# A change to a kernel

A Trainium2 kernel in raw Bass. Each change is traced through the code before it is run; then its result is given, and at the end why.

## The inputs

From the reference program:

~~~python
D_MODEL = 1024
BATCH = 1
SEQ = 256
DEPTH = 1
NSA_WIDTH = D_MODEL // 2
POOL_WIDTH = D_MODEL // 4
SGU_WIDTH = D_MODEL // 4
MIX_WIDTH = NSA_WIDTH + POOL_WIDTH + SGU_WIDTH
NSA_HEADS = 8
NSA_KV_GROUPS = 2
HEADS_PER_GROUP = NSA_HEADS // NSA_KV_GROUPS
HEAD_DIM = NSA_WIDTH // NSA_HEADS
KV_WIDTH = NSA_KV_GROUPS * HEAD_DIM
GATE_WIDTH = NSA_HEADS * 3
CMP_STRIDE = 16
CMP_LEN = 2 * CMP_STRIDE
CMP_HIDDEN = 2 * HEAD_DIM
SEL_BLOCK = 64
SEL_TOPK = 16
N_LOCAL_SEL = 2
SEL_RATIO = SEL_BLOCK // CMP_STRIDE
SEL_AGG = (1.0, 2.0, 2.0, 2.0, 1.0)
FORCE_SCORE = 1e9
WINDOW = 512
Q_BLOCK = 128
REL_BUCKETS = 32
REL_MAX_DIST = 1024
POOL_WINDOWS = (2, 4, 8, 16)
POOL_GROUPS = len(POOL_WINDOWS)
POOL_CH = POOL_WIDTH // POOL_GROUPS
SGU_GROUPS = 4
SGU_CH = SGU_WIDTH // SGU_GROUPS
SGU_CHUNK = 128
IN_WIDTHS = (NSA_WIDTH, KV_WIDTH, KV_WIDTH, KV_WIDTH, KV_WIDTH, KV_WIDTH, KV_WIDTH,
             GATE_WIDTH, POOL_WIDTH, SGU_WIDTH, SGU_WIDTH)
MEM_LEN = 256
def setup_inputs(seed=0):
    out = dict(first_inputs(seed))
    for name, value in second_inputs(seed + 1).items():
        if name != "x":
            out[name + "_2"] = value
    return out
def setup_inputs(seed=0):
    import zlib
    import numpy as np
    out = dict(_drawn_inputs(seed))
    spreads = {}
    factors = {'cmp_b1': 8.0,
     'cmp_b2': 8.0,
     'sgu_norm_b': 8.0,
     'conv_b': 6.864,
     'mlstm_head_norm_w_2': 7.432}
    for name, (base, spread) in spreads.items():
        noise = np.random.default_rng([zlib.crc32(name.encode()), seed]).standard_normal(out[name].shape)
        drawn = base * np.exp(spread * noise) if base else spread * noise
        out[name] = __import__('jax').numpy.asarray(drawn.astype(out[name].dtype))
    for name, factor in factors.items():
        out[name] = (out[name] * factor).astype(out[name].dtype)
    return out
~~~

## The kernel

This version passes the check below. Parts that the changes do not touch are left out, as marked.

~~~python
from contextlib import ExitStack
import concourse.bass as bass
from concourse import mybir
F32 = mybir.dt.float32
F32R = mybir.dt.float32r
ALU = mybir.AluOpType
ACT = mybir.ActivationFunctionType
AX = mybir.AxisListType
P = 128
S = 256
META = 16
T = META + S
D = 1024
KT = D // P
# ... lines 15 to 21 stand in the diff
LHEADS = 4
EPS = 1e-6
MASKED = -1.0e30
SLOTS = 4
AHEAD = SLOTS - 1
_LAYOUT = [("kc", 1), ("vc", 1), ("vsw", 2), ("ks", 1), ("kw", 1), ("cmp", 4), ("q", 4), ("gates", 1), ("sgu_v", 2), ("sgu_u", 2),
# ... lines 28 to 52 left out
NORM_X, NORM_MEM, NORM_MIX, NORM_X1, NORM_MEMOUT, NORM_X2, NORM_FFN, NORM_H0, NORM_H1, NORM_FINAL = range(10)
PRE_X, PRE_H1 = range(2)
RAW_X1, RAW_X2, RAW_H0, RAW_H1 = range(4)
ACT_MEM = 4
ACT_FFN = ACT_MEM + MEM_HEADS
ACT_CONV = ACT_FFN + FFN_TILES
# ... lines 59 to 65 stand in the diff
        self.eng, self.sem, self.count = eng, sem, 0
    def note(self, ins):
        ins.then_inc(self.sem, 1)
        self.count += 1
        return ins
    def wait(self):
        self.eng.wait_ge(self.sem, self.count)
    def link(self, ins):
        self.note(ins)
        self.wait()
def build(nc, weights, x_in, mem_in, meta_in, params, rel_bias, onehot, out, bias_rows):
    with ExitStack() as ctx:
        def sb(name, shape, dt=F32):
            return ctx.enter_context(nc.sbuf_tensor(name, shape, dt))
        def sem(name):
            return ctx.enter_context(nc.semaphore(name))
# ... lines 82 to 89 left out
        MH = sb("MH", [P, KT, S], F32R)
        ML = sb("ML", [P, KT, S], F32R)
# ... lines 92 to 94 left out
        ident = sb("ident", [P, P])
        ones_d = sb("ones_d", [P, P])
# ... lines 97 to 104 left out
        rb = sb("rb", [33, HEADS])
# ... lines 106 to 110 left out
        def ar(off, *dims):
            n = 1
            for d in dims:
                n *= d
            v = AR[:, off:off + n]
            if len(dims) == 1:
                return v
            if len(dims) == 2:
                return v.rearrange("p (a b) -> p a b", a=dims[0])
            if len(dims) == 3:
                return v.rearrange("p (a b c) -> p a b c", a=dims[0], b=dims[1])
            return v.rearrange("p (a b c d) -> p a b c d", a=dims[0], b=dims[1], c=dims[2])
        bias = ar(0, HEADS, S)
# ... lines 124 to 128 left out
        PcT = ar(4096, GROUPS, S)
        qT = ar(4608, 4, S)
        kT = ar(5632, 2, S)
        Vtok = ar(6144, 2, 2, P)
        VX = ar(6656, GROUPS, 4, HD)
        hc = ar(7168, GROUPS, 4, 32)
# ... lines 135 to 141 stand in the diff
        m16 = ar(8384, 16)
        s16 = ar(8400, 16)
        KTm = ar(8448, KT, S)
        VM = ar(0, KT, 2, P)
        hot = ar(10496, 512)
        vec = ar(11008, 512)
# ... lines 148 to 165 left out
        mem_raw = yv[:, 0:2048].rearrange("p (a b) -> p a b", a=KT)
# ... lines 167 to 206 left out
        SC = psum("scores", 1024)
        PTB = psum("turned", 1024)
        OB = [psum("outs0", 512), psum("outs1", 512)]
# ... lines 210 to 214 left out
        bias_stored, bias_loaded, out_stored = sem("bias_stored"), sem("bias_loaded"), sem("out_stored")
# ... lines 216 to 222 left out
        raw_hi, raw_lo, squared_rstd, u_tapped = sem("raw_hi"), sem("raw_lo"), sem("squared_rstd"), sem("u_tapped")
        c_conv, c_scaled = sem("c_conv"), sem("c_scaled")
        normed, normed_hi, normed_lo = sem("normed"), sem("normed_hi"), sem("normed_lo")
        mem_normed, mem_hi, mem_lo = sem("mem_normed"), sem("mem_hi"), sem("mem_lo")
        rstd_ready = sem("rstd_ready")
# ... lines 228 to 237 stand in the diff
        sgu_gated, mix_hi, mix_lo, kc_zero = sem("sgu_gated"), sem("mix_hi"), sem("mix_lo"), sem("kc_zero")
        gate_turned, gate_ready = sem("gate_turned"), sem("gate_ready")
        cs_ready, cs_shifted, cs_exp, cp_ready, cp_turned, cp_copied = (
            sem("cs_ready"), sem("cs_shifted"), sem("cs_exp"), sem("cp_ready"), sem("cp_turned"), sem("cp_copied"))
        scores, max_ready, exped, probs, turned, copied, outs = (
# ... lines 243 to 269 left out
        def raw_parts(lo):
            return (lambda k: XH[:, k, lo:T]), (lambda k: XL[:, k, lo:T])
        def l_in(part, lo):
            return lambda k: part[:, (8 + k) * T + lo:(9 + k) * T]
        def l_out(part, k):
            if k < 8:
                return (XH if part is AH else XL)[:, k, 0:S]
            return (MH if part is AH else ML)[:, k - 8, :]
        def ffn_hi(k):
            return a_hi(k) if k < 16 else MH[:, k - 16, :]
        def ffn_lo(k):
            return a_lo(k) if k < 16 else ML[:, k - 16, :]
        block = ctx.enter_context(nc.Block())
        @block.sync
        def _(sp):
            sp.dma_start(rb[0:32, :], rel_bias).then_inc(rel_loaded, 16)
            sp.dma_start(hot[0:33, :], onehot).then_inc(rel_loaded, 16)
# ... lines 287 to 294 left out
            sp.dma_start(mem_raw, mem_in).then_inc(mem_loaded, 16)
# ... lines 296 to 311 left out
        def _(pool):
            chain = Chain(pool, pool_steps)
            def sum_squares(ready, lo):
                ready(0)
                for m in range(1, KT - 1):
                    ready(m)
                    ins = nc.gpsimd.tensor_tensor(SS[:, lo:T], SQ[:, 0, lo:T] if m == 1 else SS[:, lo:T], SQ[:, m, lo:T], ALU.add)
# ... lines 319 to 321 left out
            def rest(pre, lo, h, l):
                for k in range(1, KT, 2):
                    pool.wait_ge(normed_hi, 8 * pre + k + 1)
                    nc.gpsimd.tensor_tensor(l(k), SQ[:, k, lo:T], h(k).bitcast(F32), ALU.subtract).then_inc(rest_pool, 1)
            nc.gpsimd.memset(ones_d[:, :], 1.0 / D).then_inc(consts_ready, 1)
            nc.gpsimd.memset(ones_h[:, :], 1.0 / 512).then_inc(consts_ready, 1)
            nc.gpsimd.memset(ones_1[:, :], 1.0).then_inc(consts_ready, 1)
            chain.link(nc.gpsimd.memset(ident[:, :], 0.0))
            chain.link(nc.gpsimd.memset(sel[:, :, :], 0.0))
            nc.gpsimd.affine_select(out=ident[:, :], in_=ident[:, :], compare_op=ALU.not_equal, fill=1.0, base=0,
                                    pattern=[[-1, P]], channel_multiplier=1).then_inc(consts_ready, 1)
            nc.gpsimd.affine_select(out=sel[:, :, :], in_=sel[:, :, :], compare_op=ALU.not_equal, fill=1.0, base=0,
                                    pattern=[[-1, LHEADS], [0, P]], channel_multiplier=1).then_inc(consts_ready, 1)
            pool.wait_ge(consts_ready, 7)
            pool.wait_ge(mem_loaded, 16)
            nc.gpsimd.tensor_tensor(KTm[:, :, :], mem_raw, mem_raw, ALU.mult).then_inc(mem_sq, 1)
            nc.gpsimd.memset(AR[:, 2048:3072], 0.0).then_inc(rf_zero, 1)
            rest(PRE_X, META, *raw_parts(META))
# ... lines 340 to 345 stand in the diff
                                    pattern=[[0, 4], [1, P]], channel_multiplier=-1).then_inc(sgu_masked, 1)
            pool.wait_ge(cmp_in, 1)
            nc.gpsimd.memset(AR[:, 3584:4096], 0.0).then_inc(pc_zero, 1)
            pool.wait_ge(bias_copied, 1)
            pool.dma_start(bias_rows, vec[0:HEADS, :]).then_inc(bias_stored, 16)
            pool.wait_ge(bias_stored, 16)
            pool.dma_start(bias, bass.AP(tensor=bias_rows.tensor, offset=bias_rows.offset + S - 127,
                                         ap=[[1, P], [512, HEADS], [1, S]])).then_inc(bias_loaded, 16)
            pool.wait_ge(mem_lo, 1)
# ... lines 355 to 358 left out
            chain.link(nc.gpsimd.tensor_tensor(wA[:, :, 1:T], pT[:, :, 1:T], pT[:, :, 0:T - 1], ALU.add))
            chain.link(nc.gpsimd.tensor_tensor(wB[:, :, 3:T], wA[:, :, 3:T], wA[:, :, 1:T - 2], ALU.add))
# ... lines 361 to 363 left out
            chain.link(nc.gpsimd.tensor_tensor(wA[:, 1, 7:T], wB[:, 1, 7:T], wB[:, 1, 3:T - 4], ALU.add))
            chain.link(nc.gpsimd.tensor_tensor(pd[0:64, 1, :], wA[0:64, 1, META:T], inv[0:64, 1, :], ALU.mult))
            chain.link(nc.gpsimd.tensor_tensor(wB[64:128, 1, 15:T], wA[64:128, 1, 15:T], wA[64:128, 1, 7:T - 8], ALU.add))
            chain.link(nc.gpsimd.tensor_tensor(pd[64:128, 1, :], wB[64:128, 1, META:T], inv[64:128, 1, :], ALU.mult))
            nc.gpsimd.tensor_tensor(pd, pd, pT[:, :, META:T], ALU.subtract).then_inc(pool_diff, 1)
            for update, name in enumerate(("w_out", "mo", "down")):
                if name == "down":
                    for p in range(FFN_TILES):
# ... lines 372 to 375 left out
                        nc.gpsimd.tensor_tensor(ffn_lo(p), Ft[:, p % 2, :], ffn_hi(p).bitcast(F32), ALU.subtract).then_inc(act_lo, 1)
# ... lines 377 to 379 left out
                for k in (POOL_FROM, POOL_FROM + 1):
                    chain.link(nc.gpsimd.tensor_tensor(Y[:, k, META:T], Y[:, k, META:T], rstd[:, META:T], ALU.mult))
                    nc.gpsimd.tensor_tensor(XR[:, k, META:T], XR[:, k, META:T], Y[:, k, META:T], ALU.add).then_inc(x_updated_pool, 1)
# ... lines 383 to 395 left out
        def _(act):
# ... lines 397 to 405 left out
            def take_root(e, w, lo, dst=root):
                nc.scalar.activation(small[:, 157:158], eps_col, ACT.Sqrt)
                act.wait_ge(stat_ready, e + 1)
                nc.scalar.activation(dst[:, lo:T], OB[1][:, 0:w], ACT.Sqrt, bias=eps_col).then_inc(root_ready, 1)
            def to_hi(pre, lo, dst, k):
                act.wait_ge(normed, 8 * pre + k + 1)
                nc.scalar.activation(dst(k), SQ[:, k, lo:T], ACT.Copy).then_inc(normed_hi, 1)
# ... lines 413 to 417 left out
            def raw_to_hi(lo, u, gain):
                dst = raw_parts(lo)[0]
                for k in range(KT):
                    wait_x(u, k)
                    nc.scalar.activation(dst(k), XR[:, k, lo:T], ACT.Copy, scale=col(gain, k)).then_inc(raw_hi, 1)
            def square_x(lo, update):
                for k in range(0, KT, 2):
                    wait_x(update, k + 1)
                    nc.scalar.activation(SQ[:, k:k + 2, lo:T], XR[:, k:k + 2, lo:T], ACT.Square).then_inc(sq_ready, 2)
# ... lines 427 to 443 left out
            nc.scalar.activation(vec[0:HEADS, :], OB[0][0:HEADS, :], ACT.Copy).then_inc(bias_copied, 1)
# ... lines 445 to 447 left out
            for g in range(GROUPS):
                src = acc(t)[g * HD:(g + 1) * HD, 0:S]
                chain.note(nc.scalar.activation(KC2[0:HD, 0, g, :], src, ACT.Copy))
                last = nc.scalar.activation(KC2[HD:P, 0, g, 0:S - 1], src[:, 1:S], ACT.Copy)
                if g == 0:
                    chain.note(last)
# ... lines 454 to 457 left out
            nc.scalar.activation(root_m[:, 0:S], PTB[:, 0:S], ACT.Sqrt, bias=eps_col).then_inc(root_ready, 1)
# ... lines 459 to 462 left out
            for j in range(4):
# ... lines 464 to 467 left out
                if j == 0:
                    act.wait_ge(cmp_hidden, 1)
                    nc.scalar.activation(hk, OB[1][:, 0:32], ACT.Gelu_apprx_tanh, bias=col("cmp_b1", 0)).then_inc(cmp_copied, 1)
                    act.wait_ge(hc_zero, 1)
                    for r in range(4):
                        nc.scalar.activation(hc[:, :, r, 0:NCMP], OB[0][:, 0:32].rearrange("p (g c) -> p g c", g=2)[:, :, 0:NCMP],
                                             ACT.Gelu_apprx_tanh, bias=col("cmp_b1", 1)).then_inc(cmp_copied, 1)
                if j == 2:
                    act.wait_ge(mem_normed, 1)
                    nc.scalar.activation(MH[:, :, :], mem_raw, ACT.Copy).then_inc(mem_hi, 1)
# ... lines 478 to 482 left out
            nc.scalar.activation(Sc[:, :, :, :], Sc[:, :, :, :], ACT.Exp).then_inc(cs_exp, 1)
            def out_hi(j):
                act.wait_ge(outs, j + 1)
                nc.scalar.activation(a_hi(j), OB[j % 2][:, 0:S], ACT.Copy).then_inc(act_hi, 1)
            def fill_act(h):
# ... lines 488 to 491 left out
                if h == 1:
# ... lines 493 to 497 left out
                    nc.scalar.activation(rs2, mv[:, :, 1], ACT.Sqrt, bias=eps_col).then_inc(sgu_root, 1)
                if h == 2:
                    act.wait_ge(mem_lo, 1)
# ... lines 501 to 504 left out
            for h in range(HEADS):
                n = CHUNK["sgu_v"] + 2 * h
                if h < HEADS - 1:
                    ahead(n)
                act.wait_ge(max_ready, h + 1)
                for b in range(4):
                    lo, w = (P * b, P) if b < 2 else (S * (b - 1), S)
                    last = nc.scalar.activation(Sx[:, lo:lo + w], Sx[:, lo:lo + w], ACT.Exp, bias=mx4[:, b:b + 1],
                                                accum_out=sm4[:, b:b + 1])
                    if b < 3:
                        chain.note(last)
                chain.wait()
                last.then_inc(exped, 1)
                if h < HEADS - 1:
# ... lines 519 to 521 left out
                if h == 0:
                    act.wait_ge(cp_turned, 1)
                    nc.scalar.activation(PcT[:, :, :], OB[0][:, 0:512].rearrange("p (g t) -> p g t", g=2),
                                         ACT.Copy).then_inc(cp_copied, 1)
                act.wait_ge(turned, h + 1)
                nc.scalar.activation(PTx[:, :, :], PTB[:, :].rearrange("p (b t) -> p b t", b=2)[:, :, 0:384],
# ... lines 528 to 558 left out
            def m_exp(h):
# ... lines 560 to 562 left out
                for b in range(2):
                    last = nc.scalar.activation(Em[:, h % 2, b, :], SC[:, (h % 2) * 512 + b * S:(h % 2) * 512 + (b + 1) * S],
                                                ACT.Exp, bias=small[:, 16 + 2 * h + b:17 + 2 * h + b],
# ... lines 566 to 569 left out
            def m_copy(h):
# ... lines 571 to 573 left out
                nc.scalar.activation(PTm[:, h % 2, :, :], PTB[:, (h % 2) * 512:(h % 2) * 512 + 512].rearrange("p (m t) -> p m t", m=2),
                                     ACT.Copy).then_inc(m_copied, 1)
            def m_hi(h):
                act.wait_ge(m_outs, h + 1)
                nc.scalar.activation(AH[:, 2 * h * S:(2 * h + 2) * S], OB[h % 2][:, :], ACT.Copy).then_inc(act_hi, 1)
# ... lines 579 to 609 left out
            def ffn_act(p, i, hidden):
                for v in range(2):
# ... lines 612 to 614 left out
                    nc.scalar.activation((Gt, Vt)[v][:, p % 2, :], Ut[:, v, :], ACT.Identity, bias=taps[:, p + 2 * i, 4 * v + 3:4 * v + 4],
# ... lines 616 to 664 left out
            for m in range(KT):
                ahead(CHUNK["lk"] + m)
                if m == 3:
                    wait_evacuated(act, TILE["lgates"])
                    nc.scalar.activation(gx[0:36, :], gx[0:36, :], ACT.Identity, bias=col("gate_b")[0:36]).then_inc(g_raw, 1)
# ... lines 670 to 672 left out
                    nc.scalar.activation(gl[32:36, :], ge[32:36, :], ACT.Ln, bias=ones_1[32:36, 0:1]).then_inc(g_ln, 1)
# ... lines 674 to 679 left out
            def decay(h):
# ... lines 681 to 685 left out
                chain.note(nc.scalar.activation(Dl[:, 0:S], PTB[:, 0:S], ACT.Exp, bias=acol[:, 1, h:h + 1]))
                chain.note(nc.scalar.activation(Dl[:, S:S + P], PTB[:, P:S], ACT.Exp, bias=acol[:, 2, h:h + 1]))
                chain.wait()
                nc.scalar.activation(Dl[0:META, 384:640], PTB[0:META, 0:S], ACT.Exp,
                                     bias=acol[0:META, 0, h:h + 1]).then_inc(l_decay, 1)
                if h:
                    act.wait_ge(l_hn, h)
                nc.scalar.activation(em, PTB[:, S:2 * S], ACT.Exp).then_inc(l_decay, 1)
# ... lines 694 to 705 left out
            for h in range(LHEADS):
# ... lines 707 to 718 left out
                nc.scalar.activation(lroot, PTB[:, 512:512 + S], ACT.Sqrt, bias=eps_col).then_inc(l_root, 1)
# ... lines 720 to 735 left out
        def _(pe):
            def stat(e, src, w, dst):
                for k in range(KT):
                    src(k)
                    last = nc.tensor.matmul(dst, ones_d[:, :], (SQ[:, k, T - w:T] if e != NORM_MEM else KTm[:, k, :]),
                                            start=(k == 0), stop=(k == KT - 1))
                last.then_inc(stat_ready, 1)
            def stat_x(e, count, w):
                stat(e, lambda k: pe.wait_ge(sq_ready, 8 * count + k + 1), w, OB[1][:, 0:w])
            def stat_sum(e, count, last_ready, w):
                pe.wait_ge(sum_ready, count)
                nc.tensor.matmul(OB[1][:, 0:w], ones_d[:, :], SS[:, T - w:T], start=True, stop=False)
                last_ready()
                nc.tensor.matmul(OB[1][:, 0:w], ones_d[:, :], SQ[:, KT - 1, T - w:T], start=False, stop=True).then_inc(stat_ready, 1)
            def stat_y(e, count, name):
                stat_sum(e, count, lambda: wait_evacuated(pe, TILE[name] + KT - 1), S)
            def keep_warm(products):
                for _ in range(products):
                    nc.tensor.matmul(OB[0][:, 0:P], ones_d[:, :], ident[:, :], start=True, stop=True)
            def begin(n, t, first, i=0):
                pe.wait_ge(lo_ready, n + 1 + 4 * i)
                if first and t >= 2:
                    pe.wait_ge(evacuated[t % 2], t // 2 + 2 * i)
            def chunk(n, t, xh, xl, w, i=0, k0=0, nk=KT, total=KT, ready=None, order=None):
                begin(n, t, k0 == 0, i)
                s = n % SLOTS
                order = order or range(k0, k0 + nk)
# ... lines 763 to 793 left out
            def xla(k):
                return XL[:, k, :]
            def pre_ready(pre):
                return lambda k: pe.wait_ge((normed_lo, rest_pool)[k % 2], 4 * pre + k // 2 + 1)
            pe.wait_ge(consts_ready, 7)
            keep_warm(WARM_START)
# ... lines 800 to 809 stand in the diff
            pair_tokens(CHUNK["vsw"], TILE["vsw"], xh, xl)
            chunk(CHUNK["ks"], TILE["ks"], xh, xl, S)
            chunk(CHUNK["kw"], TILE["kw"], xh, xl, S)
            pe.wait_ge(cmp_in, 2)
            for c in range(2):
                n, t = CHUNK["cmp"] + 2 * c, TILE["cmp"]
# ... lines 816 to 828 left out
            nc.tensor.transpose(OB[1][:, 0:32], ch[0:32, 0:P], ident[0:32, 0:32])
            nc.tensor.transpose(OB[0][:, 0:32], ch[32:64, P:S], ident[32:64, 32:64]).then_inc(cmp_hidden, 1)
# ... lines 831 to 834 left out
            for g in range(GROUPS):
                nc.tensor.matmul(OB[0][g * HD:(g + 1) * HD, 0:NCMP], w2[:, 0:HD], hk[:, g * 16:g * 16 + NCMP],
                                 start=True, stop=True)
            for g in range(GROUPS):
                last = nc.tensor.matmul(OB[0][:, 64 + g * HD:64 + (g + 1) * HD], hc[:, g, :, :].rearrange("p a b -> p (a b)"),
# ... lines 840 to 845 left out
            for j in range(4):
                wait_evacuated(pe, TILE["q"] + j)
                for b in range(2):
                    o = (b * 4 + j) * 32
                    last = nc.tensor.matmul(PTB[:, o:o + 32], qT[:, j, b * P:(b + 1) * P], kcmp[:, :, :].rearrange("p g c -> p (g c)"),
# ... lines 851 to 853 left out
            for b in range(2):
                last = nc.tensor.transpose(OB[1][:, b * 24:(b + 1) * 24], gT[0:24, b * P:(b + 1) * P], ident[0:24, 0:24])
# ... lines 856 to 867 left out
            def pool_products():
                pe.wait_ge(pool_diff, 1)
                pw = col("pool_w", 0, 128).rearrange("p (a b) -> p a b", a=2)
                for r in range(2):
                    t = TILE["pool_mix"] + r
                    pe.wait_ge(evacuated[t % 2], t // 2)
                    for j in range(2):
                        last = nc.tensor.matmul(acc(t)[r * HD:(r + 1) * HD, j * S:(j + 1) * S], pw[r * HD:(r + 1) * HD, j, :],
                                                pd[r * HD:(r + 1) * HD, j, :], start=True, stop=True)
                last.then_inc(pool_mixed, 1)
# ... lines 878 to 884 stand in the diff
                    pe.wait_ge(max_ready, h)
                q = qT[g * HD:(g + 1) * HD, j, :]
                for r in range(2):
                    k = kT[g * HD:(g + 1) * HD, r, :]
                    nc.tensor.matmul(SC[:, r * P:(r + 1) * P], q[:, 0:P], k[:, 0:P], start=True, stop=True)
                for r in range(2):
                    k = kT[g * HD:(g + 1) * HD, r, :]
                    last = nc.tensor.matmul(SC[:, 512 + r * S:512 + (r + 1) * S], q[:, P:S], k, start=True, stop=True)
                last.then_inc(scores, 1)
            def turn(h):
# ... lines 895 to 899 left out
                for r in range(2):
                    o = r * 512
                    nc.tensor.transpose(PTB[:, o:o + P], Sx[:, r * P:(r + 1) * P], ident[:, :])
                    nc.tensor.transpose(PTB[:, o + P:o + S], Sx[:, S + r * S:S + r * S + P], ident[:, :])
                    last = nc.tensor.transpose(PTB[:, o + S:o + S + P], Sx[:, S + r * S + P:S + (r + 1) * S], ident[:, :])
                last.then_inc(turned, 1)
            def pv(h):
# ... lines 907 to 912 left out
                o = OB[j % 2][g * HD:(g + 1) * HD, 0:S]
# ... lines 914 to 919 left out
            def mem_h(k):
                return MH[:, k, :]
            def mem_l(k):
                return ML[:, k, :]
            for h in range(HEADS):
                qk(h)
                if h == 0:
# ... lines 927 to 929 left out
                    for g in range(GROUPS):
                        for b in range(2):
                            last = nc.tensor.transpose(OB[0][:, g * S + b * P:g * S + (b + 1) * P],
                                                       Pc[:, b, g, :, :].rearrange("p a b -> p (a b)"), ident[:, :])
                    last.then_inc(cp_turned, 1)
                elif h < HEADS - 1:
                    name, c = (("sgu_u", 0), ("pool", 0), ("mk", 0), ("mk", 2), ("mk", 4), ("mk", 6))[h - 1]
                    x = (mem_h, mem_l) if name == "mk" else (xh, xl)
                    if h == 3:
                        pe.wait_ge(mem_lo, 1)
                    chunk(CHUNK[name] + c, TILE[name] + c, *x, S)
                    pv(h - 1)
                    chunk(CHUNK[name] + c + 1, TILE[name] + c + 1, *x, S)
# ... lines 943 to 950 stand in the diff
                    pe.wait_ge(act_lo, k + 1)
                else:
                    pe.wait_ge(mix_lo, k - 3)
            for m in range(KT):
                chunk(CHUNK["w_out"] + m, TILE["w_out"] + m, a_hi, a_lo, S, ready=mix_ready if m == 0 else None,
# ... lines 956 to 961 left out
            def m_qk(h):
# ... lines 963 to 966 left out
                for b in range(2):
                    for j in range(2):
                        last = nc.tensor.matmul(SC[:, (h % 2) * 512 + b * S:(h % 2) * 512 + (b + 1) * S],
# ... lines 970 to 972 left out
            def m_turn(h):
# ... lines 974 to 976 left out
                for m in range(2):
                    for b in range(2):
                        last = nc.tensor.transpose(PTB[:, (h % 2) * 512 + m * S + b * P:(h % 2) * 512 + m * S + (b + 1) * P],
                                                   Em[:, h % 2, b, m * P:(m + 1) * P], ident[:, :])
                last.then_inc(m_turned, 1)
            def m_pv(h):
# ... lines 983 to 987 left out
                for v in range(2):
                    for m in range(2):
                        last = nc.tensor.matmul(OB[h % 2][:, v * S:(v + 1) * S], VM[:, 2 * h + v, m, :], PTm[:, h % 2, m, :],
# ... lines 991 to 1019 left out
            keep_warm(WARM)
            def ffn_pe(i, first=False):
                for r in range(4):
                    chunk(CHUNK["up"] + r, TILE["up"] + r, xh, xl, S, i=i, ready=raw_ready(RAW_X2) if first and r == 0 else None)
                    if first and r == 0:
# ... lines 1025 to 1033 left out
            keep_warm(WARM)
            def conv_pe(i, first=False):
                for r in range(4):
                    chunk(CHUNK["conv_in"] + r, TILE["conv_in"] + r, xha, xla, T, i=i, ready=raw_ready(RAW_H0) if first and r == 0 else None)
                    if first and r == 0:
# ... lines 1039 to 1050 left out
            for s, (lo, w) in enumerate(((0, META), (META, P), (META + P, P))):
                last = nc.tensor.transpose(OB[0][0:w, 4 * s:4 * s + 4], gA[0:LHEADS, lo:lo + w], ident[0:LHEADS, 0:LHEADS])
# ... lines 1053 to 1055 left out
            def l_qk(h):
# ... lines 1057 to 1061 left out
                for j in range(2):
                    nc.tensor.matmul(SC[:, 0:S], lk[:, 2 * h + j, META:META + P], lq[:, 2 * h + j, :],
                                     start=(j == 0), stop=(j == 1))
                for j in range(2):
                    nc.tensor.matmul(SC[:, S:S + P], lk[:, 2 * h + j, META + P:T], lq[:, 2 * h + j, P:S],
                                     start=(j == 0), stop=(j == 1))
                for j in range(2):
                    last = nc.tensor.matmul(SC[0:META, 512:512 + S], lk[:, 2 * h + j, 0:META], lq[:, 2 * h + j, :],
                                            start=(j == 0), stop=(j == 1))
                last.then_inc(l_scores, 1)
            def l_bcast(h):
                if h:
                    pe.wait_ge(l_decay, 2 * h)
                nc.tensor.matmul(PTB[:, 0:S], sel[:, h, :], negM[:, META:T], start=True, stop=True)
                nc.tensor.matmul(PTB[:, S:2 * S], sel[:, h, :], negFM[:, META:T], start=True, stop=True).then_inc(l_rows, 1)
            def l_pv(h):
# ... lines 1078 to 1081 left out
                for s, w, p, lo in parts:
                    nc.tensor.matmul(PTB[:, 512 + lo:512 + S], ones_1[0:w, :], p, start=(s == 0), stop=(s == 2))
                for v in range(4):
                    o = OB[v // 2][:, (v % 2) * S:(v % 2 + 1) * S]
                    for s, w, p, lo in parts:
                        c = 512 * h + v * P
                        last = nc.tensor.matmul(o[:, lo:S], lv[0:w, s, c:c + P], p, start=(s == 0), stop=(s == 2))
                last.then_inc(l_num, 1)
            def v_turn(m):
# ... lines 1091 to 1095 left out
                o = OB[m % 2]
                nc.tensor.transpose(o[:, 0:P], lvT[:, m % 2, META:META + P], ident[:, :])
                nc.tensor.transpose(o[:, P:2 * P], lvT[:, m % 2, META + P:T], ident[:, :])
                nc.tensor.transpose(o[0:META, 2 * P:3 * P], lvT[:, m % 2, 0:META], ident[:, :]).then_inc(l_vturned, 1)
# ... lines 1100 to 1110 left out
            for h in range(LHEADS):
# ... lines 1112 to 1119 left out
                for v in range(4):
                    last = nc.tensor.matmul(PTB[:, 512:512 + S], ones_h[:, :], sqh[:, v, :], start=(v == 0), stop=(v == 3))
# ... lines 1122 to 1130 left out
        def _(dve):
            chain = Chain(dve, vec_steps)
            V = nc.vector
            def lo(n, i=0):
                dve.wait_ge(hi_ready, n + 1 + 4 * i)
                s = n % SLOTS
                V.tensor_tensor(w_lo[:, s, :], raw[:, s, :], w_hi[:, s, :].bitcast(F32), ALU.subtract).then_inc(lo_ready, 1)
            def ahead(n, i=0):
                if n + AHEAD < NCHUNKS:
                    lo(n + AHEAD, i)
# ... lines 1141 to 1144 left out
            def apply_norm(pre, gain, a, h, l, k):
# ... lines 1146 to 1149 left out
                if k >= 0 and k % 2 == 0:
                    dve.wait_ge(normed_hi, 8 * pre + k + 1)
                    V.tensor_tensor(l(k), SQ[:, k, a:T], h(k).bitcast(F32), ALU.subtract).then_inc(normed_lo, 1)
            def raw_rest(u, gain, a, k):
                dve.wait_ge(raw_hi, 8 * u + k + 1)
                V.scalar_tensor_tensor(out=XL[:, k, a:T], in0=XR[:, k, a:T], scalar=col(gain, k),
                                       in1=XH[:, k, a:T].bitcast(F32), op0=ALU.mult, op1=ALU.subtract).then_inc(raw_lo, 1)
            def post_norm(e, update, gain, a):
# ... lines 1158 to 1160 left out
                for k in range(0, POOL_FROM, 2):
                    chain.note(V.tensor_tensor(Y[:, k:k + 2, META:T], Y[:, k:k + 2, META:T],
                                               rstd[:, META:T].unsqueeze(1).to_broadcast([P, 2, S]), ALU.mult))
                    if k:
                        add(k - 2, update, scaled)
                add(POOL_FROM - 2, update, scaled)
                for k in range(KT):
                    raw_rest(update, gain, a, k)
            def add(k, update, scaled):
                dve.wait_ge(vec_steps, scaled + k // 2 + 1)
                V.tensor_tensor(XR[:, k:k + 2, META:T], XR[:, k:k + 2, META:T], Y[:, k:k + 2, META:T], ALU.add).then_inc(x_updated, 1)
            V.memset(rb[32:33, :], MASKED).then_inc(consts_ready, 1)
            V.memset(small[:, 158:159], EPS).then_inc(consts_ready, 1)
            lo(0)
# ... lines 1175 to 1178 left out
            lo(1)
            lo(2)
# ... lines 1181 to 1183 left out
            for g in range(GROUPS):
                src = acc(t)[g * HD:(g + 1) * HD, 0:S]
                chain.note(V.tensor_copy(KC2[0:HD, 1, g, :], src))
                last = V.tensor_copy(KC2[HD:P, 1, g, 0:S - 1], src[:, 1:S])
                if g == 0:
# ... lines 1189 to 1196 stand in the diff
            wait_evacuated(dve, TILE["vc"])
            chain.wait()
            pos = col("cmp_pos", 0, 32).rearrange("p (a b) -> p a b", a=2)
            for v in range(2):
                for g in range(GROUPS):
                    src = KC2[:, v, g, :].rearrange("p (c l) -> p l c", l=CSTRIDE)
                    for half in range(2):
                        ks = slice(8 * half, 8 * half + 8)
                        chain.note(V.tensor_tensor(RF[:, ks, v, g, 0:NCMP], src[:, 0:CSTRIDE:2, half:half + NCMP],
                                                   pos[:, v, ks].unsqueeze(2).to_broadcast([P, 8, NCMP]), ALU.add))
# ... lines 1207 to 1210 left out
            V.tensor_tensor(AL[:, 2048:3072], rf, AH[:, 2048:3072].bitcast(F32), ALU.subtract).then_inc(cmp_in, 1)
# ... lines 1212 to 1216 left out
            freed(V.tensor_copy(Vtok[:, :, :, :].rearrange("p r b c -> p b r c"),
                                acc(t)[:, :].rearrange("p (b r c) -> p b r c", b=2, r=2)), t)
            ahead(n + 1)
            for j, name in enumerate(("ks", "kw")):
                n, t = CHUNK[name], TILE[name]
# ... lines 1222 to 1229 stand in the diff
            ahead(n + 2)
            wait_chunk(dve, n + 3)
            freed(V.tensor_copy(ch[0:64, :], acc(t)[0:64, 0:S]), t)
            ahead(n + 3)
            for j in range(2):
                ahead(CHUNK["q"] + j)
            for k in range(KT):
                last = V.scalar_tensor_tensor(out=mem_raw[:, k, :], in0=mem_raw[:, k, :], scalar=col("g_mem_kv", k),
                                              in1=rstd_m[:, 0:S], op0=ALU.mult, op1=ALU.mult)
                if k < KT - 1:
                    chain.note(last)
# ... lines 1241 to 1245 left out
            for g in range(GROUPS):
                rows = slice(g * HD, (g + 1) * HD)
                chain.note(V.tensor_scalar(kcmp[rows, g, 0:NCMP], OB[0][rows, 0:NCMP], col("cmp_b2k")[rows], None, ALU.add))
            for g in range(GROUPS):
                chain.note(V.tensor_tensor(vcmp[:, g, :], OB[0][:, 64 + g * HD:64 + (g + 1) * HD], col("cmp_b2v", 0, 64), ALU.add))
            chain.wait()
            dve.wait_ge(vx_zero, 1)
            for j in range(4):
                last = V.tensor_copy(VX[32 * j:32 * j + 32, :, j, :], vcmp[32 * j:32 * j + 32, :, :])
                if j < 3:
                    chain.note(last)
            chain.wait()
            last.then_inc(cmp_kv, 2)
            ahead(CHUNK["q"] + 3)
            ahead(CHUNK["gates"])
            dve.wait_ge(gate_turned, 1)
# ... lines 1262 to 1273 stand in the diff
            chain.link(V.tensor_scalar(m16, m16, MASKED * 1e-10, None, ALU.max))
            V.tensor_tensor(sc, sc, m16.unsqueeze(2).to_broadcast([P, 16, NCMP]), ALU.subtract).then_inc(cs_shifted, 1)
            dve.wait_ge(cs_exp, 1)
            chain.link(V.tensor_reduce(s16, sc, AX.X, ALU.add))
            chain.link(V.tensor_scalar(s16, s16, 1.0, None, ALU.max))
# ... lines 1279 to 1282 left out
            dve.wait_ge(pc_zero, 1)
            for b in range(2):
                last = V.tensor_tensor(Pc[:, b, :, :, 0:NCMP].rearrange("p g j c -> p (g j) c"), Sc[:, b, :, :],
                                       s16[:, 8 * b:8 * b + 8].unsqueeze(2).to_broadcast([P, 8, NCMP]), ALU.mult)
# ... lines 1287 to 1289 left out
            def out_lo(j):
                dve.wait_ge(act_hi, j + 1)
                V.tensor_tensor(a_lo(j), OB[j % 2][:, 0:S], a_hi(j).bitcast(F32), ALU.subtract).then_inc(act_lo, 1)
            sbias = col("sgu_bias", 0, 256).rearrange("p (a b) -> p a b", a=2)
            def fill_dve(h):
                if h == 0:
                    wait_evacuated(dve, TILE["sgu_v"])
                    for b in range(2):
                        chain.note(V.bn_stats(stats[:, b, :], vg[:, b, :]))
                    chain.wait()
                    for b in range(2):
                        last = V.bn_aggr(mv[:, b, :], stats[:, b, :])
# ... lines 1302 to 1309 stand in the diff
                    for b in range(2):
                        chain.note(V.tensor_scalar(vn[:, b, :], vg[:, b, :], mv[:, b, 0:1], rs2[:, b:b + 1], ALU.subtract, ALU.mult))
                    chain.wait()
                    for gain, op in (("sgu_g", ALU.mult), ("sgu_b", ALU.add)):
                        last = V.tensor_tensor(vn[:, :, :], vn[:, :, :], col(gain, 0, 256).unsqueeze(1).to_broadcast([P, 2, 256]), op)
# ... lines 1315 to 1320 stand in the diff
                        wait_chunk(dve, n)
                        freed(V.tensor_copy(KTm[:, c, :], acc(t)[:, 0:S]), t)
                if h == HEADS - 1:
                    t = TILE["sgu_mix"]
                    dve.wait_ge(sgu_mixed, 1)
                    freed(V.tensor_tensor(vg[:, :, :].rearrange("p j (n t) -> p j n t", n=2),
                                          acc(t)[:, :].rearrange("p (j n t) -> p j n t", j=2, n=2),
                                          sbias.unsqueeze(2).to_broadcast([P, 2, 2, P]), ALU.add), t)
# ... lines 1329 to 1331 left out
                    for r in range(2):
                        t, rows = TILE["pool_mix"] + r, slice(r * HD, (r + 1) * HD)
                        for j in range(2):
                            last = V.tensor_scalar(t512[rows, j * S:(j + 1) * S], acc(t)[rows, j * S:(j + 1) * S],
                                                   col("pool_scale", j)[rows], None, ALU.mult)
                            if j == 0:
                                chain.note(last)
                        chain.wait()
                        freed(last, t)
            dve.wait_ge(bias_loaded, 16)
            for h in range(HEADS):
# ... lines 1343 to 1346 left out
                chain.note(V.tensor_tensor(Sx[:, 0:S].rearrange("p (r s) -> p r s", r=2), SC[:, 0:S].rearrange("p (r s) -> p r s", r=2),
                                           bias[:, h, 127::-1].unsqueeze(1).to_broadcast([P, 2, P]), ALU.add))
                chain.link(V.tensor_tensor(Sx[:, S:768].rearrange("p (r s) -> p r s", r=2), SC[:, 512:1024].rearrange("p (r s) -> p r s", r=2),
                                           bias[:, h, 255::-1].unsqueeze(1).to_broadcast([P, 2, S]), ALU.add))
                chain.note(V.tensor_reduce(mx4[:, 0:2], Sx[:, 0:S].rearrange("p (r s) -> p r s", r=2), AX.X, ALU.max, negate=True))
                last = V.tensor_reduce(mx4[:, 2:4], Sx[:, S:768].rearrange("p (r s) -> p r s", r=2), AX.X, ALU.max, negate=True)
                chain.wait()
# ... lines 1354 to 1359 stand in the diff
                chain.link(V.tensor_tensor(rc4.rearrange("p (b r) -> p b r", b=2), rc4.rearrange("p (b r) -> p b r", b=2),
                                           gtok[:, :, 3 * hh + 1:3 * hh + 3], ALU.mult))
                for b in range(4):
                    a, w = (P * b, P) if b < 2 else (S * (b - 1), S)
                    last = V.tensor_scalar(Sx[:, a:a + w], Sx[:, a:a + w], rc4[:, b:b + 1], None, ALU.mult)
                    if b < 3:
                        chain.note(last)
                chain.wait()
                last.then_inc(probs, 1)
                if h < HEADS - 1:
# ... lines 1370 to 1376 stand in the diff
            for j in range(2):
                dve.wait_ge(mix_hi, 3 + j)
                V.tensor_tensor(a_lo(6 + j), vg[:, j, :], a_hi(6 + j).bitcast(F32), ALU.subtract).then_inc(mix_lo, 1)
            out_lo(3)
            for m in range(KT):
                ahead(CHUNK["w_out"] + m)
# ... lines 1383 to 1387 left out
            def m_maximum(h):
                dve.wait_ge(m_scores, h + 1)
                V.tensor_reduce(small[:, 16 + 2 * h:18 + 2 * h], SC[:, (h % 2) * 512:(h % 2) * 512 + 512].rearrange("p (b m) -> p b m", b=2),
# ... lines 1391 to 1399 left out
            def m_lo(h):
                dve.wait_ge(act_hi, ACT_MEM + h + 1)
                V.tensor_tensor(AL[:, 2 * h * S:(2 * h + 2) * S], OB[h % 2][:, :], AH[:, 2 * h * S:(2 * h + 2) * S].bitcast(F32),
                                ALU.subtract).then_inc(act_lo, 1)
# ... lines 1404 to 1429 left out
            def ffn_dve(p, i, first=False):
                for v in range(2):
                    n, t = CHUNK["up"] + 2 * p + v, TILE["up"] + 2 * p + v
                    wait_chunk(dve, n, i)
                    if not first:
# ... lines 1435 to 1438 left out
                    elif not first:
                        ffn_taps(p - 1, 1, i)
                    ahead(n, i)
            def ffn_taps(p, v, i):
                dst = (Gt, Vt)[v][:, p % 2, :]
                dve.wait_ge(f_init, 2 * p + v + 1 + 4 * i)
                chain.link(V.scalar_tensor_tensor(out=dst[:, 1:S], in0=Ut[:, v, 0:S - 1], scalar=taps[:, p + 2 * i, 4 * v + 1:4 * v + 2],
                                                  in1=dst[:, 1:S], op0=ALU.mult, op1=ALU.add))
                V.scalar_tensor_tensor(out=dst[:, 2:S], in0=Ut[:, v, 0:S - 2], scalar=taps[:, p + 2 * i, 4 * v:4 * v + 1],
                                       in1=dst[:, 2:S], op0=ALU.mult, op1=ALU.add).then_inc(u_tapped, 1)
            ffn_dve(0, 0, first=True)
# ... lines 1450 to 1463 left out
            def conv_dve(i):
# ... lines 1465 to 1473 left out
                chain.link(V.scalar_tensor_tensor(out=Yc, in0=CX[:, 1:T + 1], scalar=ctaps[:, i, 1:2], in1=Yc, op0=ALU.mult, op1=ALU.add))
                V.scalar_tensor_tensor(out=Yc, in0=CX[:, 0:T], scalar=ctaps[:, i, 0:1], in1=Yc, op0=ALU.mult, op1=ALU.add).then_inc(c_conv, 1)
# ... lines 1476 to 1487 left out
                V.tensor_tensor(a_lo(i, T), Fc, a_hi(i, T).bitcast(F32), ALU.subtract).then_inc(act_lo, 1)
# ... lines 1489 to 1491 left out
            for m in range(KT):
# ... lines 1493 to 1495 left out
                freed(V.tensor_tensor(XR[:, m, :], acc(t)[:, 0:T], XR[:, m, :], ALU.add), t)
# ... lines 1497 to 1499 left out
            def lk_tiles(first, end):
                for m in range(first, end):
# ... lines 1502 to 1511 left out
            chain.note(V.memset(gone[0:LHEADS, :], 1.0))
            dve.wait_ge(g_raw, 1)
            chain.note(V.tensor_scalar(lf[32:36, :], gx[32:36, :], 0.0, None, ALU.min))
            chain.wait()
            dve.wait_ge(g_ln, 1)
            chain.link(V.tensor_tensor(lf[0:LHEADS, :], lf[32:36, :], gl[32:36, :], ALU.subtract))
            lk_tiles(5, 6)
            chain.link(V.tensor_tensor_scan(gF[0:LHEADS, :], gone[0:LHEADS, :], lf[0:LHEADS, :], 0.0, ALU.mult, ALU.add))
            V.tensor_tensor(gA[0:LHEADS, :], gx[0:LHEADS, :], gF[0:LHEADS, :], ALU.subtract).then_inc(g_rows, 1)
# ... lines 1521 to 1525 left out
            V.tensor_tensor(negFM, negM, gF[0:LHEADS, :], ALU.subtract).then_inc(g_rows, 1)
# ... lines 1527 to 1529 left out
            chain.note(V.tensor_copy(acol[0:META, 0, :], OB[0][0:META, 0:4]))
            last = V.tensor_copy(acol[:, 1:3, :], OB[0][:, 4:12].rearrange("p (a b) -> p a b", a=2))
# ... lines 1532 to 1535 left out
            def l_weights(h):
                dve.wait_ge(l_scores, h + 1)
                dve.wait_ge(l_masked, 2 * h + 2)
                V.tensor_tensor(Pl[:, 0:S], SC[:, 0:S], Dl[:, 0:S], ALU.mult).then_inc(l_probs, 1)
                V.tensor_tensor(Pl[:, S:S + P], SC[:, S:S + P], Dl[:, S:S + P], ALU.mult).then_inc(l_probs, 1)
                V.tensor_tensor(Pl[0:META, 384:640], SC[0:META, 512:512 + S], Dl[0:META, 384:640], ALU.mult).then_inc(l_probs, 1)
            def v_copy(m):
                dve.wait_ge(l_vturned, m + 1)
                o = OB[m % 2]
                c = slice(m * P, (m + 1) * P)
                chain.note(V.tensor_copy(lv[0:META, 2, c], o[0:META, 2 * P:3 * P]))
# ... lines 1547 to 1558 left out
            def l_lo(e):
                dve.wait_ge(act_hi, base_hi + e + 1)
                V.tensor_tensor(l_out(AL, e), hn[:, e % 4, :], l_out(AH, e).bitcast(F32), ALU.subtract).then_inc(act_lo, 1)
            for h in range(LHEADS):
# ... lines 1563 to 1567 left out
                chain.link(V.scalar_tensor_tensor(out=rden, in0=PTB[:, 512:512 + S], scalar=-1.0, in1=em, op0=ALU.mult, op1=ALU.max))
                chain.link(V.tensor_tensor(rden, PTB[:, 512:512 + S], rden, ALU.max))
                chain.link(V.reciprocal(rden, rden))
                for v in range(2):
                    last = V.tensor_tensor(hn[:, 2 * v:2 * v + 2, :], OB[v][:, :].rearrange("p (a b) -> p a b", a=2),
# ... lines 1573 to 1596 left out
            for m in range(KT):
# ... lines 1598 to 1601 left out
                freed(V.tensor_tensor(XR[:, m, META:T], acc(t)[:, 0:S], XR[:, m, META:T], ALU.add), t)
# ... lines 1603 to 1609 left out
def _pack_weights(np, a):
    ar = np.arange
# ... lines 1612 to 1644 left out
    lq, lk, lv, lo, lz, lg = np.split(a["mlstm_in_w_2"][0], [1024, 2048, 4096, 6144, 8192], axis=1)
    parts += [narrow(lg, np.concatenate([ar(4), ar(32, 36)]))] + lin(lk) + lin(lq) + lin(lv)
    o, z = lin(lo), lin(lz)
# ... lines 1648 to 1695 left out
def kernel(**inputs):
# ... lines 1697 to 1716 left out
    bias_rows = nc.dram_tensor("bias_rows", (HEADS, 512), F32, kind="Internal").ap()
# ... lines 1718 to 1720 left out
~~~

## The check

Each version is built for the chip and then run in the instruction-level simulator with its race detector on. The run must end, and the outputs must be finite and agree with the reference within bounds. A version can fail by a data race, a semaphore race, a deadlock, NaN or inf, wrong values, a read of memory that it has not written, or a refusal by the build. The simulator fills memory that was never written with NaN and refuses most reads of bytes that still belong to an earlier tile. The race detector takes semaphore waits and drains, with what follows from them, as order. Queue order serves between TensorE's matmuls and transposes, except in the row-tile case below; on another engine it does not order a compute instruction's write after an earlier compute instruction's read, whatever the distance. It also counts as data races, when nothing orders them, two engines on one PSUM bank and 32-partition quadrant, reads included; two matmuls from different row tiles of one tiling mode into one bank and quadrant; and two Pool instructions in which different Q7 cores both read or both write the same 16 partitions, the cores being counted from each operand's start partition. A wait on an engine's compute instruction covers its earlier compute instructions. Most reads of SBUF or PSUM bytes last written under another tensor's name are refused, padding included.

## Change 1, to the kernel above

~~~diff
--- before.py
+++ after.py
@@ -15,7 +15,7 @@
 HEADS, GROUPS, HD = 8, 2, 64
 NCMP = 15
 CSTRIDE = 16
-CMP_BIASES = NCMP + P // CSTRIDE
+CMP_FIRST = P // CSTRIDE - 1
 FFN_TILES = 22
 E_TILES = 16
 MEM_HEADS = 4
@@ -59,7 +59,7 @@
 ACT_LSTM = ACT_CONV + E_TILES
 SQ_H1, SQ_FINAL = 32, 40
 WARM = 28
-WARM_START = 10
+WARM_START, WARM_X = 10, 12
 POOL_FROM = 6
 class Chain:
     def __init__(self, eng, sem):
@@ -135,7 +135,6 @@
         hk = ar(7424, 32)
         kcmp = ar(12064, GROUPS, 16)
         vcmp = ar(7472, GROUPS, HD)
-        cb = ar(7600, CMP_BIASES, HEADS)
         Sc = ar(7840, 2, HEADS, NCMP)
         gT = ar(8080, S)
         gtok = ar(8336, 2, 24)
@@ -228,10 +227,9 @@
         y_ready, x_updated = sem("y_ready"), sem("x_updated")
         act_ready, act_hi, act_lo = sem("act_ready"), sem("act_hi"), sem("act_lo")
         bias_vec, bias_copied = sem("bias_vec"), sem("bias_copied")
-        cmp_bias = sem("cmp_bias")
         cmp_in = sem("cmp_in")
         cmp_out, cmp_kv = sem("cmp_out"), sem("cmp_kv")
-        cb_copied, pc_zero, hc_zero, vx_zero = sem("cb_copied"), sem("pc_zero"), sem("hc_zero"), sem("vx_zero")
+        pc_zero, hc_zero, vx_zero, sc_masked = sem("pc_zero"), sem("hc_zero"), sem("vx_zero"), sem("sc_masked")
         sgu_var, sgu_root, sgu_normed, sgu_mixed, sgu_biased = (
             sem("sgu_var"), sem("sgu_root"), sem("sgu_normed"), sem("sgu_mixed"), sem("sgu_biased"))
         pool_padded, pool_diff, pool_mixed, pool_scaled = sem("pool_padded"), sem("pool_diff"), sem("pool_mixed"), sem("pool_scaled")
@@ -340,6 +338,7 @@
             nc.gpsimd.memset(hc[:, :, :, :], 0.0).then_inc(hc_zero, 1)
             nc.gpsimd.memset(VX[:, :, :, :], 0.0).then_inc(vx_zero, 1)
             nc.gpsimd.memset(kcmp[:, :, :], 0.0).then_inc(kc_zero, 1)
+            nc.gpsimd.memset(Sc[:, 0, :, CMP_FIRST:NCMP], MASKED).then_inc(sc_masked, 1)
             pool.wait_ge(params_loaded, 16)
             sw = col("sgu_w", 0, 512).rearrange("p (h t) -> p h t", h=4)
             nc.gpsimd.affine_select(out=sw, in_=sw, compare_op=ALU.is_ge, fill=0.0, base=0,
@@ -800,10 +799,7 @@
             stat_x(NORM_X, 0, S)
             pe.wait_ge(rel_loaded, 32)
             nc.tensor.matmul(OB[0][0:HEADS, :], rb[:, :], hot[0:33, :], start=True, stop=True).then_inc(bias_vec, 1)
-            for i in range(CMP_BIASES):
-                lo = S - 31 - CSTRIDE * (NCMP - 1) + CSTRIDE * i
-                last = nc.tensor.matmul(SC[:, i * HEADS:(i + 1) * HEADS], hot[0:33, lo:lo + P], rb[:, :], start=True, stop=True)
-            last.then_inc(cmp_bias, 1)
+            keep_warm(WARM_X)
             chunk(CHUNK["kc"], TILE["kc"], xh, xl, S, ready=pre_ready(PRE_X))
             chunk(CHUNK["vc"], TILE["vc"], xh, xl, S)
             stat(NORM_MEM, lambda k: pe.wait_ge(mem_sq, 1), S, PTB[:, 0:S])
@@ -878,7 +874,6 @@
             def qk(h):
                 j, g = h // 2, h % 2
                 if h == 0:
-                    pe.wait_ge(cb_copied, 1)
                     wait_evacuated(pe, TILE["kw"])
                     wait_evacuated(pe, TILE["q"] + 3)
                 else:
@@ -943,8 +938,8 @@
                 else:
                     sgu_products()
                     pv(h - 1)
-                    pool_products()
                 turn(h)
+            pool_products()
             pv(HEADS - 1)
             def mix_ready(k):
                 if k < 4:
@@ -1189,8 +1184,6 @@
                     chain.note(last)
             freed(last, t)
             ahead(n)
-            dve.wait_ge(cmp_bias, 1)
-            V.tensor_copy(cb[:, :, :].rearrange("p a b -> p (a b)"), SC[:, 0:CMP_BIASES * HEADS]).then_inc(cb_copied, 1)
             dve.wait_ge(rf_zero, 1)
             dve.wait_ge(params_loaded, 16)
             wait_evacuated(dve, TILE["kc"])
@@ -1222,8 +1215,6 @@
                 wait_chunk(dve, n)
                 freed(V.tensor_copy(kT[:, j, :], acc(t)[:, 0:S]), t)
                 ahead(n)
-            dve.wait_ge(cmp_bias, 1)
-            V.tensor_copy(cb[:, :, :].rearrange("p a b -> p (a b)"), SC[:, 0:CMP_BIASES * HEADS]).then_inc(cb_copied, 1)
             n, t = CHUNK["cmp"], TILE["cmp"]
             ahead(n)
             ahead(n + 1)
@@ -1262,12 +1253,14 @@
             chain.link(V.tensor_scalar(gtok[:, :, :], OB[1][:, 0:48].rearrange("p (a b) -> p a b", a=2), 1.0, None, ALU.add))
             chain.link(V.reciprocal(gtok[:, :, :], gtok[:, :, :]))
             dve.wait_ge(cs_ready, 1)
+            dve.wait_ge(bias_loaded, 16)
+            dve.wait_ge(sc_masked, 1)
             for b in range(2):
-                first = NCMP - 1 + b * P // CSTRIDE
+                blocks = CMP_FIRST + b * (P // CSTRIDE)
                 for g in range(GROUPS):
-                    chain.note(V.tensor_tensor(Sc[:, b, 4 * g:4 * g + 4, :],
-                                               PTB[:, b * P:(b + 1) * P].rearrange("p (j g c) -> p j g c", j=4, g=2)[:, :, g, 0:NCMP],
-                                               cb[:, first::-1, g:HEADS:2][:, 0:NCMP, :].rearrange("p c h -> p h c"), ALU.add))
+                    chain.note(V.tensor_tensor(Sc[:, b, 4 * g:4 * g + 4, 0:blocks],
+                                               PTB[:, b * P:(b + 1) * P].rearrange("p (j g c) -> p j g c", j=4, g=2)[:, :, g, 0:blocks],
+                                               bias[:, g:HEADS:2, CSTRIDE * (blocks - 1)::-CSTRIDE], ALU.add))
             chain.wait()
             sc = Sc[:, :, :, :].rearrange("p b h c -> p (b h) c")
             chain.link(V.tensor_reduce(m16, sc, AX.X, ALU.max))
@@ -1302,8 +1295,6 @@
                         if b == 0:
                             chain.link(last)
                     last.then_inc(sgu_var, 1)
-                    dve.wait_ge(mem_hi, 1)
-                    V.tensor_tensor(ML[:, :, :], mem_raw, MH[:, :, :].bitcast(F32), ALU.subtract).then_inc(mem_lo, 1)
                 if h == 2:
                     dve.wait_ge(sgu_root, 1)
                     chain.link(V.reciprocal(rs2, rs2))
@@ -1315,6 +1306,10 @@
                         if op == ALU.mult:
                             chain.link(last)
                     last.then_inc(sgu_normed, 1)
+            def fill_late(h):
+                if h == 1:
+                    dve.wait_ge(mem_hi, 1)
+                    V.tensor_tensor(ML[:, :, :], mem_raw, MH[:, :, :].bitcast(F32), ALU.subtract).then_inc(mem_lo, 1)
                 if 3 <= h < HEADS - 1:
                     for c in range(2 * (h - 3), 2 * (h - 3) + 2):
                         n, t = CHUNK["mk"] + c, TILE["mk"] + c
@@ -1354,6 +1349,8 @@
                 last.then_inc(max_ready, 1)
                 if h < HEADS - 1:
                     ahead(n)
+                if h:
+                    fill_dve(h - 1)
                 dve.wait_ge(exped, h + 1)
                 chain.link(V.reciprocal(rc4, sm4))
                 hh = 4 * (h % 2) + h // 2
@@ -1370,7 +1367,7 @@
                     ahead(n + 1)
                 if h >= 2 and h % 2 == 0:
                     out_lo(h // 2 - 1)
-                fill_dve(h)
+                fill_late(h)
             for j in range(2):
                 dve.wait_ge(mix_hi, 1 + j)
                 V.tensor_tensor(a_lo(4 + j), t512[:, j * S:(j + 1) * S], a_hi(4 + j).bitcast(F32), ALU.subtract).then_inc(mix_lo, 1)
~~~

### Trace

1. Hunks in the diff's order, no judgement.
- `CMP_BIASES` (23) goes; `CMP_FIRST = 128 // 16 - 1 = 7` arrives.
- `WARM_X = 12` is added.
- `cb` (AR 7600 to 7783) goes, as do `cmp_bias` and `cb_copied`; `sc_masked` arrives.
- Pool: new memset of `Sc[:, 0, :, 7:15]` with MASKED, incrementing `sc_masked`.
- PE start: the 23 matmuls into `SC` go; `keep_warm(WARM_X)` stands after the `bias_vec` matmul.
- `qk(0)` loses its wait on `cb_copied`.
- `pool_products()` moves behind the last `turn(h)`, ahead of `pv(7)`.
- DVE: both `cb` copies and their `cmp_bias` waits go.
- DVE: compressed scores add slices of `bias`, after waits on `bias_loaded` and `sc_masked`, for 7 or 15 blocks.
- DVE: `fill_dve` is split; `fill_dve(h - 1)` runs after `max_ready`, `fill_late(h)` at the end of the trip.

2. Does the new `bias` slice pick the same values as `cb`? Formerly `lo = 256 - 31 - 224 + 16i = 1 + 16i`, read at i = 14 + 8b - c, which gives row element 225 + 128b - 16c + p. The DMA gives `bias[p, h, s] = row[h, 129 + p + s]`. The new s starts at `16 * (blocks - 1)` and steps by -16. For b=0, blocks=7: s = 96, 80, ..., 0, seven values, element 225 - 16c + p. For b=1, blocks=15: s = 224, ..., 0, fifteen values, element 353 - 16c + p. Middle trip b=1, c=7: s=112, element 241 + p, against the old 225 + 128 - 112 + p = 241 + p. The values agree. Shapes are [P, 4, 7] or [P, 4, 15] on all three operands, with one PSUM input and one SBUF input on DVE.

3. Is the hole at b=0, c from 7 to 14, filled soundly? The first left-out block has element 113 + p, at most 240. Scores use element 256 + p - key, so every element below 256 is a future key and masked. The memset writes MASKED under the AR name in partitions 0 to 127, columns 7 to 14 of each head; the DVE adds cover 0 to 6. Together they write all 15. Rows with no visible block have a maximum near -1e30, clamped to -1e20; the exponent is then hugely negative, exp gives 0, and the sum is clamped to 1. No inf arises. `Sc` spans AR 7840 to 8079, clear of `vcmp` (ends at 7599) and `gT` (starts at 8080). The new wait on `sc_masked` covers the Pool write.

4. Can the earlier `bias_loaded` wait deadlock? Pool reaches its bias DMAs after `cmp_in` 1, which DVE raises ahead of the AL[2048:3072] subtraction, and `bias_copied`, which ACT raises before its KC2 copies. Both precede this DVE wait, and Pool's printed waits before the load need nothing after it. The load then completes and the wait passes at 16. The later wait at 16 is only redundant.

5. What does `keep_warm(WARM_X)` write beside its neighbours? The function runs `nc.tensor.matmul(OB[0][:, 0:P], ones_d[:, :], ident[:, :], start=True, stop=True)`. That is columns 0 to 127 of the `outs0` bank, all 128 partitions. The instruction immediately before it is `nc.tensor.matmul(OB[0][0:HEADS, :], rb[:, :], hot[0:33, :], ...).then_inc(bias_vec, 1)`, which writes partitions 0 to 7, columns 0 to 511, of the same bank. Its consumer is ACT: `nc.scalar.activation(vec[0:HEADS, :], OB[0][0:HEADS, :], ACT.Copy).then_inc(bias_copied, 1)`.

6. Is there an order between that ACT read and the twelve matmuls? PE has no wait between the increment of `bias_vec` and `keep_warm`; nothing makes it wait for `bias_copied`. Trip 1 of `keep_warm` can start as soon as the bias matmul is issued; trips 6 and 12 touch the same bytes. ACT is released at `bias_vec` 1, so its read of bank `outs0`, quadrant 0, may overlap all twelve writes. The Trainium skill's PSUM page says a TensorE write and a ScalarE read on one bank and quadrant collide, with no arbitration. The bytes overlap as well: partitions 0 to 7, columns 0 to 127.

7. Could the old code hide the same hazard? The removed matmuls wrote `SC`, another PSUM tensor, and `chunk` writes `acc(t)`. The earlier `keep_warm(WARM_START)` precedes the bias matmul on PE and so falls before its value. The hazard is therefore new. Could ACT be ordered behind `keep_warm` by a hidden wait in lines 427 to 442? Those lines are left out. Such an order would remove the race but leave `vec` columns 0 to 127 holding ones_d times ident, 1/1024. Bias elements start at 129, so those columns would go unread by the bias load. The printed lines show only `bias_vec` as the matching signal; the copy also precedes ACT's KC2 copies, which consume the first projections. No printed line orders ACT behind the warm-up.

8. Correcting the value consequence: the lowest element the bias load reads is 129 + 0 + 0 = 129, beyond column 127. A clobbered range alone would thus be harmless; the conflict itself remains, on overlapping bytes and on the bank.

9. `qk(0)` loses only a guard on the `SC` read by the removed copies; no such reader remains before it. That closes with the removal.

10. The split of fills: DVE trips h=1 to 7 call `fill_dve(0)` to `fill_dve(6)`. The `if h == HEADS - 1` block sits below `def fill_late`, so it runs at `fill_late(7)`. `mem_lo` comes from `fill_late(1)`, before PE's wait at h=3. `sgu_normed` comes from `fill_dve(2)` in trip 3, before PE's `sgu_products` at h=7. ACT's fill bodies are partly left out; no cycle shows.

11. `pool_products` after `turn(7)`: that turn needs `probs` 8, which DVE raises before `fill_late(7)`. DVE then evacuates `sgu_mix` on `sgu_mixed`, already issued in PE's trip 7, and waits for the pool products. PE's `evacuated` waits are met in that order. No cycle.

12. Weighing: the bias arithmetic, mask, early load wait and moved fills hold on the printed lines. The unordered pair is PE's `keep_warm(WARM_X)` writes to `OB[0][:, 0:128]` against ACT's read of `OB[0][0:8, :]`. It stands on every schedule for a detector that goes by waits, and it comes early in the run. The expected failure is a data race on that PSUM bank.

Verdict before the run: it fails with a data race (chance of passing: 5 in 100).

### Result

The version failed with a data race.

~~~text
PsumBankConflict: PSUM bank conflict (core 0): Activation READ(outs0) and the earlier PE WRITE(outs0) both use PSUM bank 6, partitions 0-31, and nothing orders them: the earlier instruction is PE instruction #31 and engine Activation is only synchronized with PE instructions through #19.
Prior Instruction I-2268 :  PE Matmult out=[dt.float32@outs0_set:[[512, 128], [1, 128]]] in=[dt.float32@ident_set:[[128, 128], [1, 128]], dt.float32@ones_d_set:[[128, 128], [1, 128]]] start_tensor_calc=True stop_tensor_calc=True tile_size=(128, 128) tile_position=(0, 0) 
Current Instruction I-505 : ACT Activation wait:S[bias_vec]>=1 out=[dt.float32@AR_set+11008:[[12200, 8], [1, 512]]] in=[dt.float32@outs0_set:[[512, 8], [1, 512]], 0, 1, 0] func=ActivationFunctionType.Copy  update:S[bias_copied]++1
~~~

## Trying a fix

Steps 5 and 6 found this. Ten warm-up, eight statistic and one bias product make PE #19, which `bias_vec` covers; the twelve `WARM_X` products end at #31. The repair puts them under that signal: issued before the bias product, they need no wait for `bias_copied`.

~~~diff
--- before.py
+++ after.py
@@ -798,7 +798,7 @@
             keep_warm(WARM_START)
             stat_x(NORM_X, 0, S)
+            keep_warm(WARM_X)
             pe.wait_ge(rel_loaded, 32)
             nc.tensor.matmul(OB[0][0:HEADS, :], rb[:, :], hot[0:33, :], start=True, stop=True).then_inc(bias_vec, 1)
-            keep_warm(WARM_X)
             chunk(CHUNK["kc"], TILE["kc"], xh, xl, S, ready=pre_ready(PRE_X))
             chunk(CHUNK["vc"], TILE["vc"], xh, xl, S)
~~~

ACT's wait for `bias_vec` 1 now covers all twelve warm-up writes, and the bias product overwrites their columns with `start=True` in queue order, so `vec` receives bias values. No count changes and no wait is added. The remaining risk is a second fault behind the first, in the split fills, the moved `pool_products()` or the `Sc` memset, where some partner lines are left out. The printed lines show none. Chance of passing: 80 in 100.

The patched version passed the check.

The pass confirms that ACT's read is ordered behind all twelve `keep_warm(WARM_X)` products, and that no further fault shows in the simulator; the patched version was not run on a chip. The patch cures the fault with no added wait. It gives up the warm-up's place behind the bias product, which now follows twelve more products on PE. The split fills and the moved `pool_products()` were not tested alone.

## Why change 1 failed

The check and the Trainium skill's PSUM page both require an order between two engines on one bank and quadrant. Before the change the matmuls behind the bias product wrote `SC`, so ACT's copy had `outs0` to itself. By the skill page an overlap on a chip raises `PSUM_COLLISION`, and colliding reads mostly return wrong data. Not run on a chip.

The trace in hindsight. The forecast of the trace was right, and steps 5 and 6 decided it. Step 3's claim that elements below 256 are masked rests on the one-hot input, which is not printed. Step 7 left lines before the ACT copy open; the message closes that doubt, since it finds no order between the two. Steps 10 and 11 rested partly on left-out fill and `turn` lines. The patched version keeps the bias slices, the mask memset, the split fills and the moved `pool_products()`, so those doubts are settled for the simulator.

To carry over. When dummy warm-up matmuls are inserted or replace real ones, compare the PSUM bank and quadrants they write with those of every earlier result that another engine may still be reading, not only that of the matmul just before them. Then look for a PE wait on that reader, or issue the dummy matmuls ahead of the matmul whose signal releases it. A semaphore raised by the producing matmul does not hold back the matmuls behind it.
